# Two adaLN layers with SSD, GLA, HGRN and S5 mixers, MLPs

A Trainium2 kernel in Tile, and a series of changes to it. Each change is traced through the code, then its result is given.

The kernel runs two modulated layers: layer 0 mixes tokens by an SSD scan and gated linear attention, layer 1 by HGRN and S5, each followed by an MLP. Large products go through TensorE as `mm3`, three matmuls on a high and a low part that `wsplit` makes with ScalarE and VectorE or GpSimd from weights loaded on the sync queue. Results land in one-bank PSUM tiles, four slots of `psd` for projections and four of `pss` for the rest, and are evacuated by ScalarE or VectorE. Python generators such as `fill`, `ad` and `s5` are advanced by `step` so that projection work is written between the pieces of the scans. Tracked tile dependences order all reads and writes; each tag's fixed slot count limits how many tiles are live, and slots go out in code order.

## The inputs

The reference program's inputs, by name, type and shape:

~~~text
x: float32 [1, 256, 1024]
c: float32 [1, 1024]
ctx: float32 [1, 256, 1024]
c_ctx: float32 [1024]
ada_w: float32 [2, 1024, 6144]
ada_b: float32 [2, 6144]
norm1_w: float32 [2, 1024]
norm2_w: float32 [2, 1024]
ssd_gla_w_in: float32 [1, 1024, 6208]
ssd_conv_w: float32 [1, 3, 3, 2048]
ssd_conv_b: float32 [1, 2048]
ssd_dt_bias: float32 [1, 2, 16]
ssd_a_log: float32 [1, 2, 16]
ssd_d: float32 [1, 16]
ssd_norm_w: float32 [1, 1024]
gla_gate_w: float32 [1, 2, 16, 512]
gla_gate_b: float32 [1, 2, 512]
gla_norm_w: float32 [1, 128]
ssd_gla_w_out: float32 [1, 2048, 1024]
hgrn_s5_w_in: float32 [1, 1024, 5504]
hgrn_lb_logits: float32 [2, 2, 1024]
hgrn_norm_w: float32 [1, 128]
s5_a_re: float32 [1, 2, 24, 64]
s5_a_im: float32 [1, 2, 24, 64]
s5_log_dt: float32 [1, 2, 24]
s5_b_re: float32 [1, 24, 64, 16]
s5_b_im: float32 [1, 24, 64, 16]
s5_c_re: float32 [1, 24, 16, 64]
s5_c_im: float32 [1, 24, 16, 64]
s5_d: float32 [1, 384]
s5_glu_w: float32 [1, 384, 384]
s5_glu_b: float32 [1, 384]
hgrn_s5_w_out: float32 [1, 1408, 1024]
mlp_w1: float32 [2, 1024, 4096]
mlp_w2: float32 [2, 4096, 1024]
final_norm_w: float32 [1024]
~~~

## The kernel

This version passes the check below. Parts that the changes do not touch are left out, as marked.

~~~python
import math
from contextlib import ExitStack
import numpy as np
import concourse.bass as bass
import concourse.tile as tile
from concourse import mybir
F32 = mybir.dt.float32
F32R = mybir.dt.float32r
I32 = mybir.dt.int32
AF = mybir.ActivationFunctionType
ALU = mybir.AluOpType
MUL, ADD, SUB, MIN, MAX = ALU.mult, ALU.add, ALU.subtract, ALU.min, ALU.max
PSUM = bass.MemoryType.PSUM
P = 128
T = 512
DM = 1024
EPS = 1e-6
RAW, HL = 4, 4
PD, PQ = 4, 4
QB, HB = 3, 12
EB, UB = 2, 2
S5R = 3
CB = 4
NALT = 100
NID = 8
DTM = 11
NF = 2
HACT = 2
ZN = 3, 1, 2, 2
ADN = 0, 6, 11, 0
WA = 0, 1
QP = -2, 1, 2, 5
VP = -2, -1, 0, -1
GP = -1, 0, 4, 6
SP = -2, -1, 1, 3, 3, 5
def emit(tc, A, out):
    nc = tc.nc
    V, S, G, PE, Q = nc.vector, nc.scalar, nc.gpsimd, nc.tensor, nc.sync
    top = ExitStack()
    def pool(name, bufs=1, side=None, stack=top, space=None):
        kw = dict(name=name, bufs=bufs, reuse_waits="tile")
        if side:
            kw["side"] = side
        if space is not None:
            kw["space"] = space
        return stack.enter_context(tc.tile_pool(**kw))
# ... lines 47 to 49 left out
    pd = pool("psd", bufs=PD, space=PSUM)
    pq = pool("pss", bufs=PQ, space=PSUM)
    def tl(p, shape, tag, dt=F32, bufs=None):
        kw = dict(tag=tag, name=tag)
        if bufs is not None:
            kw["bufs"] = bufs
        return p.tile(list(shape), dt, **kw)
    def ps_d():
        return tl(pd, [P, T], "psd")
    def ps_s():
        return tl(pq, [P, T], "pss")
    def act(out_, in_, func, scale=1.0, bias=0.0):
        S.activation(out=out_, in_=in_, func=func, scale=scale, bias=bias)
    def tt(eng, o, a, b, op):
        eng.tensor_tensor(out=o, in0=a, in1=b, op=op)
    def ts(eng, o, a, s1, op0, s2=None, op1=None):
        if op1 is None:
            eng.tensor_scalar(out=o, in0=a, scalar1=s1, scalar2=None, op0=op0)
        else:
            eng.tensor_scalar(out=o, in0=a, scalar1=s1, scalar2=s2, op0=op0, op1=op1)
    def stt(eng, o, a, s, b, op0, op1):
        eng.scalar_tensor_tensor(out=o, in0=a, scalar=s, in1=b, op0=op0, op1=op1)
    def mm(o, l, r, start=True, stop=True):
        PE.matmul(o, lhsT=l, rhs=r, start=start, stop=stop, skip_group_check=True)
    def mm3(o, l, r, start, stop):
        mm(o, l[0], r[0], start, False)
        mm(o, l[0], r[1], False, False)
        mm(o, l[1], r[0], False, stop)
    def tr(o, i, rows=P):
        PE.transpose(o, i, ident[:rows, :rows])
# ... lines 80 to 85 left out
    def asel(o, i, op, fill, base=0, cm=-1, pat=1):
        G.affine_select(out=o, in_=i, pattern=[[pat, P]], compare_op=op, fill=fill, base=base,
                        channel_multiplier=cm)
# ... lines 89 to 96 left out
    def cumsum(o, x, d):
        n = x.shape[0]
        o, x = (t_ if d == 0 else t_[:, ::-1] for t_ in (o, x))
        V.tensor_tensor_scan(out=o, data0=rz[:n], data1=x, initial=0.0, op0=MUL, op1=ADD)
    def rows(ap, pat, **kw):
        return ap.rearrange(pat, **kw)
# ... lines 103 to 116 left out
    def row(dst, ap):
        G.dma_start(out=dst, in_=ap)
# ... lines 119 to 142 left out
    row(dskip, A["ssd_d"].broadcast_to([P, 16]))
    def small_t(src, dst, n):
        ps = ps_s()
        tr(ps[:, :n], src[:n], n)
        V.tensor_copy(dst[:, :n], ps[:, :n])
    def sigmoid_(buf):
        act(buf, buf, AF.Exp, scale=-1.0)
        act(buf, buf, AF.Ln, bias=1.0)
        act(buf, buf, AF.Exp, scale=-1.0)
# ... lines 152 to 158 left out
    def conv_w(tap, m):
        r = tap * 16 + m
        return vC[:, r:r + 1] if r < P else vB[:, 64 + r - P:65 + r - P]
    lo_eng = [V]
    lo_n = [0]
    def wtile(W, k0, kt, c0, n):
        raw = tl(wp, [P, kt, n], "wraw", bufs=RAW)
        Q.dma_start(out=raw, in_=W[k0 * P:(k0 + kt) * P, c0:c0 + n].rearrange("(k p) c -> p k c", p=P))
        return wsplit(raw, kt, n)
    def wsplit(raw, kt, n):
        hi = tl(wp, [P, kt, n], "whi", F32R, bufs=HL)
        lo = tl(wp, [P, kt, n], "wlo", F32R, bufs=HL)
        act(hi, raw, AF.Copy)
        eng = lo_eng[lo_n[0] % len(lo_eng)]
        lo_n[0] += 1
        tt(eng, lo, raw, hi, SUB)
        return hi, lo
    def ada_steps(l, g3, scratch):
        ps = ps_s()
        for k in range(8):
# ... lines 179 to 200 left out
    def ada_all(scratch, *lg):
        for l, g3 in lg:
            yield from ada_steps(l, g3, scratch)
    def step(it, n=1):
        for _ in range(n):
            next(it, None)
    def drain(it):
        for _ in it:
            pass
    def mod_scale(o, l, which, ks):
        j = 8 if which == 1 else 32
        w = vA[:, 96 + 16 * (which - 1) + 8 * l:104 + 16 * (which - 1) + 8 * l]
        for s in range(2):
            stt(V, o[:, ks, s], mod[l][:, j:j + 8, s][:, ks], 1.0, w[:, ks], ADD, MUL)
    HALF = {1: slice(0, 256), 0: slice(256, 512)}
    def norm(pl, src, l, which, t0=0):
        hi = tl(hp, [P, 8, T], "hhi", F32R)
        lo = tl(hp, [P, 8, T], "hlo", F32R)
# ... lines 219 to 222 left out
        def stats(s, eng=None):
# ... lines 224 to 237 left out
            act(r, r, AF.Exp, scale=-0.5)
        def apply(s, ks=slice(0, 8)):
            if ks.start not in have:
                have.add(ks.start)
                mod_scale(scl, l, which, ks)
            a = cut(s)
            for k in range(ks.start, ks.stop):
                xh = tl(pl, [P, 256], "nxh", bufs=3)
                tt(V, xh, src(k, a), rstd[s], MUL)
                sc_, sh_ = scl[:, k, s:s + 1], sh[:, k, s:s + 1]
                act(hi[:, k, a], xh, AF.Identity, scale=sc_, bias=sh_)
                if k % NALT == 0:
                    act(xh, xh, AF.Identity, scale=sc_, bias=sh_)
                else:
                    ts(V, xh, xh, sc_, MUL, sh_, ADD)
                tt(V, lo[:, k, a], xh, hi[:, k, a], SUB)
        return (hi, lo), stats, apply
    def gemm_f(ps, w, xs, first=True, last=True):
        n_ = len(xs)
        for k, x in enumerate(xs):
            mm3(ps, (w[0][:, k], w[1][:, k]), x, first and k == 0, last and k == n_ - 1)
    def by_halves(jobs, mid=None):
        pss = [ps_d() for _ in jobs]
        for s in (1, 0):
            for ps, (w, xs, put) in zip(pss, jobs):
                gemm_f(ps[:, HALF[s]], w, xs(HALF[s]))
                put(s, ps)
            if s == 1 and mid:
                mid()
    def ktiles(x, a=slice(None)):
        return [(x[0][:, k, a], x[1][:, k, a]) for k in range(x[0].shape[1])]
    def gemm_t(W, c0, x, toks, put):
        w = [wtile(W, 4 * i, 4, c0, 256) for i in range(2)]
        for i, pair in enumerate(toks):
            ps = ps_d()
            for j, tok in enumerate(pair):
                t_ = slice(tok * P, (tok + 1) * P)
                for k in range(8):
                    wk = w[k // 4]
                    mm3(ps[:, 256 * j:256 * j + 256], (x[0][:, k, t_], x[1][:, k, t_]),
                        (wk[0][:, k % 4], wk[1][:, k % 4]), k == 0, k == 7)
            put(i, ps)
    xd = tc.dram_tile([8, P, T], F32, name="xd")
    xd2 = tc.dram_tile([8, P, 256], F32, name="xd2")
    acd = tc.dram_tile([2, 16, T], F32, name="acd")
    w1d = tc.dram_tile([2, 2, P, 12, P], F32, name="w1d")
    cld = tc.dram_tile([2, 2, P, 12, P], F32, name="cld")
    kcd = tc.dram_tile([384, 240], F32, name="kcd")
    phd = tc.dram_tile([3, P, 24, 64], F32, name="phd")
    def s5_setup(stack, side, eng):
        pl = pool("s5p", stack=stack, side=side)
# ... lines 289 to 291 left out
        def sm(shape=(P, 24)):
            n_[0] += 1
            return tl(pl, list(shape), f"v{n_[0]}")
# ... lines 295 to 300 left out
        lr = sm((24, 2, 64))
        V.tensor_copy(lr, ld.to_broadcast([24, 2, 64]))
        bs = [sm((P, 12, 16)) for _ in range(2)]
        crow = [[sm((96, 2, 64)) for _ in range(2)] for _ in range(2)]
        for i, n_k in enumerate(("re", "im")):
            src = A["s5_b_" + n_k][0].rearrange("(a t) p c -> t p a c", t=2)
            for t2 in range(2):
# ... lines 308 to 318 left out
        MAGIC = 12582912.0
        def rnd(o, x, c):
            ts(V, o, x, c, MUL)
            ts(V, o, o, MAGIC, ADD)
            ts(V, o, o, -MAGIC, ADD)
        def split(c, bits, n):
            r, parts = c, []
            for _ in range(n - 1):
                e_ = math.floor(math.log2(abs(r))) - bits + 1
                q_ = math.floor(r / 2.0 ** e_) * 2.0 ** e_
                parts.append(q_)
                r -= q_
            return parts + [r]
        def minus_k(r, k, parts):
            for c in parts:
                stt(V, r, k, -c, r, MUL, ADD)
# ... lines 335 to 394 left out
        def cmul(orr, oi, ar, ai, br, bi, shape, nbi=None, eng=eng):
            n_e = int(np.prod(shape))
            names = " ".join(f"x{i}" for i in range(len(shape)))
            dims = {f"x{i}": v_ for i, v_ in enumerate(shape)}
            a_, b_ = (tl(plc, [P, 768], n)[:, :n_e].rearrange(f"p ({names}) -> p {names}", **dims) for n in ("cma", "cmb"))
            tt(eng, a_, ar, br, MUL)
            tt(eng, b_, ai, bi, MUL)
            tt(eng, orr, a_, b_, SUB)
            tt(eng, a_, ar, bi if nbi is None else nbi, MUL)
            tt(eng, b_, ai, br, MUL)
            tt(eng, oi, a_, b_, ADD if nbi is None else SUB)
        def pwr(i, j, n):
            cmul(pw[0][:, :, i + 1:i + 1 + n], pw[1][:, :, i + 1:i + 1 + n],
                 pw[0][:, :, 1:1 + n], pw[1][:, :, 1:1 + n],
                 pw[0][:, :, j:j + 1].to_broadcast([P, 24, n]), pw[1][:, :, j:j + 1].to_broadcast([P, 24, n]),
                 (24, n))
# ... lines 411 to 445 left out
        BB = [tl(pl, [P, 24, 16], f"BB{i}") for i in range(2)]
# ... lines 447 to 466 left out
        for d in range(2):
# ... lines 468 to 477 left out
            for a0 in range(0, 12, 4):
                sl = slice(a0, a0 + 4)
                Wt = [tl(pl, [P, 4, 8, 16], f"wt{i}") for i in range(2)]
                CL = [tl(pl, [P, 4, 9, 16], f"cl{i}") for i in range(2)]
# ... lines 482 to 512 left out
    def s5_run(pl, h, dst):
# ... lines 514 to 516 left out
        def put_u(f):
            def put(s, ps):
                a = HALF[s]
                if s == 0:
                    act(usb[:, f], ps[:, a], AF.Copy)
                V.tensor_copy(uj[:, f, :, a.start // 8:a.stop // 8], ps[:, a].rearrange("p (m j) -> p j m", j=8))
            return put
        by_halves([(wtile(W1i, 0, 8, 5120 + P * f, P), lambda a: ktiles(h, a), put_u(f)) for f in range(3)])
        ud = tc.dram_tile([384, 8, 64], F32, name="ud")
        U = tl(pl, [P, 24, 64], "U")
# ... lines 527 to 587 left out
        for t2 in range(2):
            TT = ring()
# ... lines 590 to 596 left out
        for d in range(2):
            for i in range(2):
                CL = ring()
# ... lines 600 to 699 left out
    xp = pool("x", stack=lx)
    xtm = tl(xp, [P, 4, DM], "xtm")
    lay = ExitStack()
    l0 = pool("l0", stack=lay)
    vtm = tl(l0, [P, 4, DM], "vtm")
    sr = tl(l0, [P, 4, DM], "sr")
    dlr = tl(l0, [P, T], "dlr")
    ssd = ExitStack()
# ... lines 708 to 711 left out
    def dt_proj():
        raw = tl(wp, [P, 8, P], "wraw", bufs=RAW)
        V.memset(raw, 0.0)
        for i, c0 in enumerate((3072, 3088, 5152, 5168)):
            Q.dma_start(out=raw[:, :, 32 * i:32 * i + 16], in_=W0[:, c0:c0 + 16].rearrange("(k p) c -> p k c", p=P))
        w = wsplit(raw, 8, P)
        ps = ps_d()
        gemm_f(ps, w, ktiles(h))
        act(dlr, ps, AF.Copy)
    cv = ExitStack()
    cvp = pool("conv", bufs=CB, stack=cv, side="right")
    for m in order:
        if m in first:
            ps = first[m]
        else:
            w = wtile(W0, 0, 8, 1024 + P * m, P)
            ps = ps_d()
            gemm_f(ps, w, ktiles(h))
        src = tl(cvp, [P, T], "cvs")
        act(src, ps, AF.Copy)
        acc = tl(cvp, [P, T], "cva")
        act(acc, src, AF.Identity, scale=conv_w(4, m), bias=vB[:, m:m + 1])
        stt(V, acc[:, 1:256], src[:, 0:255], conv_w(3, m), acc[:, 1:256], MUL, ADD)
        stt(V, acc[:, 0:255], src[:, 1:256], conv_w(5, m), acc[:, 0:255], MUL, ADD)
        si = src[:, 256:].rearrange("p (r c) -> p r c", c=64)
        ai = acc[:, 256:].rearrange("p (r c) -> p r c", c=64)
        for dr in (-1, 0, 1):
            for dc in (-1, 0, 1):
                if dr == 0 and dc == 0:
                    continue
                ro, ri = slice(max(0, -dr), 4 - max(0, dr)), slice(max(0, dr), 4 - max(0, -dr))
                co, ci = slice(max(0, -dc), 64 - max(0, dc)), slice(max(0, dc), 64 - max(0, -dc))
                stt(V, ai[:, ro, co], si[:, ri, ci], conv_w((dr + 1) * 3 + dc + 1, m), ai[:, ro, co], MUL, ADD)
        if m == DTM:
            dt_proj()
        if m < 4:
            k = 2 * m
            Q.dma_start(out=xd.rearrange("k p t -> p k t")[:, k:k + 2], in_=xT[:, k:k + 2])
        sg = src
        ts(V, sg, acc, -44.0, MAX)
        sigmoid_(sg)
        fin = acc if m < 8 else (bT if m < 12 else cT)[:, m % 4]
        tt(G, fin, acc, sg, MUL)
        if m < 12:
            p2 = ps_s()
            for c in range(4):
                tr(p2[:, c * P:(c + 1) * P], fin[:, c * P:(c + 1) * P])
            dst = xtm[:, :, m * P:(m + 1) * P] if m < 8 else btm[:, :, (m - 8) * P:(m - 7) * P]
            act(dst, p2.rearrange("p (c f) -> p c f", c=4), AF.Copy)
    cv.close()
    x0.close()
    tmp = ExitStack()
# ... lines 764 to 774 left out
    ts(V, w_, dt_f, -1.0, ADD)
    tt(V, w_, e, w_, SUB)
    ts(V, e, e, -0.5, MUL, 1.0, ADD)
    tt(V, w_, w_, e, MUL)
    stt(V, u, u, 0.0, l_, MAX, ADD)
    tt(V, dt_f, u, w_, ADD)
    ea = tl(tp, [64, 1], "ea")
# ... lines 782 to 803 left out
    for d in range(2):
        tot = ps[:, 256 * d:256 * d + 256].rearrange("p (c h) -> p c h", c=4)[:, :, 32 * d:32 * d + 32]
        hs = slice(32 * d, 32 * d + 32)
        tt(V, wts[:, :, hs], tot, acm[:, :, hs], SUB)
        act(etot[:, :, hs], tot, AF.Exp)
    act(wts, wts, AF.Exp)
    tt(V, wts, wts, dtm, MUL)
    act(eac, acm, AF.Exp)
    tt(V, ddt, dtm[:, :, 0:16], dtm[:, :, 32:48], SUB)
    nac = tl(s1, [P, 4, 16], "nac")
    ts(V, nac, acm[:, :, 32:48], -1.0, MUL)
    s2s = ExitStack()
    s2 = pool("ssd2", bufs=2, stack=s2s, side="right")
    def bcol(t, c, lo_, n, w):
        return t[:, c, lo_:lo_ + n].unsqueeze(2).to_broadcast([P, n, w])
    def state(d, c, prev):
        xw = tl(s2, [P, DM], "xw", bufs=1)
        tt(G, xw.rearrange("p (h d) -> p h d", h=16), xtm[:, c].rearrange("p (h d) -> p h d", h=16),
           bcol(wts, c, 32 * d, 16, 64), MUL)
        o = tl(s2, [P, DM], f"H{d}", bufs=2)
        for hf in range(2):
            ps = ps_s()
            for g in range(2):
                gg = 2 * hf + g
                mm(ps[:, 256 * g:256 * g + 256], btm[:, c, gg * P:(gg + 1) * P], xw[:, gg * 256:gg * 256 + 256])
            oh = o[:, hf * T:(hf + 1) * T]
            if prev is None:
                act(oh, ps, AF.Copy)
            else:
                tt(V, oh.rearrange("p (h d) -> p h d", h=8),
                   prev[:, hf * T:(hf + 1) * T].rearrange("p (h d) -> p h d", h=8),
                   bcol(etot, c, 32 * d + 8 * hf, 8, 64), MUL)
                tt(V, oh, oh, ps, ADD)
        return o
    def scan_out(c, hs):
        S_ps = ps_s()
        for g in range(4):
            mm(S_ps[:, g * P:(g + 1) * P], bT[:, g, c * P:(c + 1) * P], cT[:, g, c * P:(c + 1) * P])
        Ssb = tl(s2, [P, 4, P], "Ssb", bufs=1)
        act(Ssb, S_ps.rearrange("p (g i) -> p g i", g=4), AF.Copy)
        sdt = tl(s2, [P, 4, P], "y", bufs=2)
        tt(G, sdt, Ssb, ident.unsqueeze(1).to_broadcast([P, 4, P]), MUL)
        sd = tl(s2, [P, 4, 1], "sd")
        V.tensor_reduce(out=sd, in_=sdt, axis=mybir.AxisListType.X, op=ADD)
        dsk = tl(s2, [P, 4, 4], "dsk")
        tt(V, dsk, dtm[:, c, 32:48].rearrange("p (g h) -> p g h", g=4), sd.to_broadcast([P, 4, 4]), MUL)
        dsk = dsk.rearrange("p g h -> p (g h)")
        tt(V, dsk, dsk, dskip, ADD)
        for hf in range(2):
            yI = ps_s()
            for g in (2 * hf, 2 * hf + 1):
                R = []
# ... lines 856 to 858 left out
                X = tl(s2, [P, 4, P], "X")
                W_ = tl(s2, [P, 4, P], "W")
                for h_ in range(4):
# ... lines 862 to 864 left out
                    else:
                        ts(V, W_[:, h_], mf, ddt[:, c, col:col + 1], MUL, dtm[:, c, 32 + col:33 + col], ADD)
                tt(G, W_, W_, Ssb[:, g].unsqueeze(1).to_broadcast([P, 4, P]), MUL)
                for h_ in range(4):
                    col = 4 * g + h_
                    if h_ < HACT:
                        act(X[:, h_], R[1][:, h_], AF.Identity, bias=nac[:, c, col:col + 1])
                    else:
                        ts(V, X[:, h_], R[1][:, h_], acm[:, c, 32 + col:33 + col], SUB)
                    stt(V, X[:, h_], R[0][:, h_], acm[:, c, col:col + 1], X[:, h_], SUB, MIN)
                act(X, X, AF.Exp)
                tt(V, X, X, W_, MUL)
                for h_ in range(4):
                    hh = 4 * g + h_
                    o_ = (g % 2) * 256 + h_ * 64
                    for q_ in (0, 64):
                        PE.matmul(yI[q_:q_ + 64, o_:o_ + 64], lhsT=X[:, h_, q_:q_ + 64], rhs=xtm[:, c, hh * 64:hh * 64 + 64], start=True, stop=True, skip_group_check=True, tile_position=(0, q_))
                yield
            xs = xtm[:, c, hf * T:(hf + 1) * T]
            xs3 = xs.rearrange("p (h d) -> p h d", h=8)
            tt(G, xs3, xs3, dsk[:, 8 * hf:8 * hf + 8].unsqueeze(2).to_broadcast([P, 8, 64]), MUL)
            tt(V, xs, xs, yI, ADD)
            for d in range(2):
                if hs[d] is None:
                    continue
                yX = ps_s()
                for g in range(2):
                    gg = 2 * hf + g
                    mm(yX[:, 256 * g:256 * g + 256], cT[:, gg, c * P:(c + 1) * P], hs[d][:, gg * 256:gg * 256 + 256])
                t1 = tl(s2, [P, T], "y", bufs=2)
                tt(V, t1.rearrange("p (h d) -> p h d", h=8), yX.rearrange("p (h d) -> p h d", h=8),
                   bcol(eac, c, 32 * d + 8 * hf, 8, 64), MUL)
                tt(G, xs, xs, t1, ADD)
    def silu_ps(pl, ps, tag, bufs):
        sg = tl(pl, [P, T], tag, bufs=bufs)
        ts(V, sg, ps, -44.0, MAX)
        sigmoid_(sg)
        tt(V, sg, sg, ps, MUL)
        return sg
    PAIRS = ((0, 1), (2, 3))
    def two(t):
        return t.rearrange("p (t c) -> p t c", t=2)
    scr = [lambda: tl(s2, [P, T], "y", bufs=2)]
    adn = [0]
    def counted(it):
        for _ in it:
            adn[0] += 1
            yield
    ad = counted(ada_all(lambda: scr[0](), (0, 1), (0, 2)))
    def v_r_proj():
        for ch in range(4):
            def put(i, ps, ch=ch):
                act(vtm[:, 2 * i:2 * i + 2, 256 * ch:256 * ch + 256], two(ps), AF.Copy)
            gemm_t(W0, 4128 + 256 * ch, h, PAIRS, put)
            yield
        for ch in range(4):
            def put(i, ps, ch=ch):
                sg = sr[:, 2 * i:2 * i + 2, 256 * ch:256 * ch + 256]
                ts(V, sg, two(ps), -44.0, MAX)
                sigmoid_(sg)
                tt(V, sg, sg, two(ps), MUL)
            gemm_t(W0, 5184 + 256 * ch, h, PAIRS, put)
            yield
    fill = v_r_proj()
    f1 = state(0, 0, None)
    b1 = state(1, 1, None)
    step(fill)
    def run_out(c, hs):
        for i, _ in enumerate(scan_out(c, hs)):
            if i % 2 == 1:
                step(fill)
    f2 = state(0, 1, f1)
    b2 = state(1, 0, b1)
# ... lines 938 to 946 left out
    def both(gens):
        out_, live = [None, None], [0, 1]
        while live:
            for d in list(live):
                try:
                    next(gens[d])
                except StopIteration as e_:
                    out_[d] = e_.value
                    live.remove(d)
        return out_
    def lin_elem(pl, d, gc, q_, k_, kscal, esc, o0, nm):
        no = 4 - o0
        n = no * P
        cumsum(gc, gc, d)
        yield
        g3 = gc.rearrange("p (c t) -> p c t", t=P)
        last, mid = (P - 1, 63) if d == 0 else (0, 64)
        v3 = lambda t, m=no: t[:, :m * P].rearrange("p (c t) -> p c t", t=P)
        ke = tl(pl, [P, T], "ke", bufs=EB)
        ns = 3 if d == 0 else 4
        tt(V, v3(ke, ns), g3[:, :ns, last:last + 1].to_broadcast([P, ns, P]), g3[:, :ns], SUB)
        yield
        act(ke[:, :ns * P], ke[:, :ns * P], AF.Exp, scale=esc)
        gm = tl(pl, [P, n], "gm", bufs=EB)
        tt(V if o0 else G, v3(gm), g3[:, o0:], g3[:, o0:, mid:mid + 1].to_broadcast([P, no, P]), SUB)
        yield
        if kscal is None:
            tt(V, ke[:, :ns * P], ke[:, :ns * P], k_[:, :ns * P], MUL)
        else:
            stt(V, ke[:, :ns * P], k_[:, :ns * P], kscal, ke[:, :ns * P], MUL, MUL)
        qt = tl(pl, [P, n], nm + "qt", bufs=UB)
        act(qt, gm, AF.Exp, scale=esc)
        yield
        kt = tl(pl, [P, n], nm + "kt", bufs=UB)
        act(kt, gm, AF.Exp, scale=-esc)
        tt(V, qt, q_, qt, MUL)
        yield
        el, em = (tl(pl, [P, 4, 1], n_, bufs=2) for n_ in ("el", "em"))
        act(el, g3[:, :, last:last + 1], AF.Exp, scale=esc)
        act(em, g3[:, :, mid:mid + 1], AF.Exp, scale=esc)
        ps = ps_s()
        for i, c in enumerate((0, 1, 2) if d == 0 else (0, 1, 3)):
            tr(ps[:, i * P:(i + 1) * P], ke[:, c * P:(c + 1) * P])
        kd = tl(pl, [P, 384], nm + "kd", bufs=UB)
        act(kd, ps[:, :384], AF.Copy)
        yield
        kl = k_[:, o0 * P:]
        if kscal is None:
            tt(V, kt, kl, kt, MUL)
# ... lines 996 to 998 left out
        return qt, kt, kd, el, em
    def lin_states(pl, d, kd, el, em, vsl, nh, o0, nm):
        dk = P // nh
        sts, prev = {}, None
# ... lines 1003 to 1020 left out
    def att_pair(att, d, slots):
        for i, (r, kt, qt, c0) in enumerate(slots):
            o = i * P
            A_, B_ = slice(c0, c0 + 64), slice(c0 + 64, c0 + P)
            if d == 0:
                mm(att[0:64, o:o + P], kt[r, A_], qt[r, c0:c0 + P])
                mm(att[64:P, o + 64:o + P], kt[r, B_], qt[r, B_])
            else:
                mm(att[0:64, o:o + 64], kt[r, A_], qt[r, A_])
                mm(att[64:P, o:o + P], kt[r, B_], qt[r, c0:c0 + P])
    def masked(pm, d, att, n):
        a3 = att[:, :n * P].rearrange("p (s i) -> p s i", s=n)
        m = (mf if d == 0 else mb).bitcast(I32).unsqueeze(1)
        if d == 0:
            V.copy_predicated(pm[0:64], m[0:64].to_broadcast([64, n, P]), a3[0:64])
            V.copy_predicated(pm[64:P, :, 64:P], m[64:P, :, 64:P].to_broadcast([64, n, 64]), a3[64:P, :, 64:P])
        else:
            V.copy_predicated(pm[0:64, :, 0:64], m[0:64, :, 0:64].to_broadcast([64, n, 64]), a3[0:64, :, 0:64])
            V.copy_predicated(pm[64:P], m[64:P].to_broadcast([64, n, P]), a3[64:P])
    def new_masks(pl, n):
        pm = [tl(pl, [P, n, P], f"pm{d}") for d in range(2)]
        for d in range(2):
            G.memset(pm[d], 0.0)
        return pm
    def lin_out(pl, pm, units, o_dst):
        n = len(units)
        if n == 2:
            a_ = ps_s()
            att = [a_[:, d * 256:] for d in range(2)]
        else:
            att = [ps_s(), ps_s()]
        for d in range(2):
            att_pair(att[d], d, [u_[d] for u_ in units])
        for d in range(2):
            masked(pm[d], d, att[d], n)
        pa = tl(pl, [P, n, P], "pa", bufs=2)
        tt(G, pa, pm[0], pm[1], ADD)
        o = ps_s()
        for i, u_ in enumerate(units):
            os_ = o[:, i * P:(i + 1) * P]
            inter = [x_ for x_ in u_[3:] if x_ is not None]
            for j, (qd_, s_) in enumerate(inter):
                mm(os_, qd_, s_, j == 0, False)
            mm(os_, pa[:, i], u_[2], not inter, True)
        o_dst(o)
    def rstd_small(t_, n):
        act(t_, t_, AF.Ln, scale=1.0 / n, bias=eps)
        act(t_, t_, AF.Exp, scale=-0.5)
    gla = ExitStack()
    g1 = pool("gla", stack=gla)
    g2 = pool("gla2", bufs=1, stack=gla)
    gw = tl(g1, [P, T], "gw")
    for d in range(2):
        S.dma_start(out=gw[64 + 32 * d:80 + 32 * d], in_=A["gla_gate_w"][0, d])
    pmask = new_masks(g1, 4)
    ssq = tl(g1, [P, 4, 4], "ssqz")
    osq = tl(g1, [P, 4, 8], "osq")
    def z_proj():
        for g in range(4):
            def put(i, ps, g=g):
                sg = silu_ps(g2, ps, "sg", 1)
                ys = xtm[:, 2 * i:2 * i + 2, 256 * g:256 * g + 256]
                tt(G, ys, ys, two(sg), MUL)
                for j in range(2):
                    S.activation(out=sg[:, 256 * j:256 * j + 256], in_=ys[:, j], func=AF.Square,
                                 accum_out=ssq[:, 2 * i + j, g:g + 1])
            gemm_t(W0, 256 * g, h, PAIRS, put)
            yield
        rstd_small(ssq, 256)
        for c in range(4):
            y3 = xtm[:, c].rearrange("p (g f) -> p g f", g=4)
            tt(V, y3, y3, ssq[:, c].unsqueeze(2).to_broadcast([P, 4, 256]), MUL)
        yield
    def vr_z():
        yield from vr
        yield from z_proj()
    fill = vr_z()
    def gla_w(t_):
        return [wtile(W0, 0, 8, c0 + P * t_, P) for c0 in (3104, 3616)]
    def gla_in(t_, ws):
        qk = []
        for w, sc in zip(ws, (0.125, 1.0)):
            ps = ps_d()
            gemm_f(ps, w, ktiles(h))
            d_ = tl(g2, [P, T], "gq" if sc != 1.0 else "gk", bufs=QB)
            act(d_, ps, AF.Copy, scale=sc)
            qk.append(d_)
        def chain(d):
            ps = ps_s()
            b0 = 64 + 32 * d
            mm(ps, gw[b0:b0 + 16, t_ * P:(t_ + 1) * P], dlr[b0:b0 + 16])
            gb = vB[:, 24 + 4 * d + t_:25 + 4 * d + t_]
            e1 = tl(g2, [P, T], "ge1", bufs=2)
            act(e1, ps, AF.Abs, bias=gb)
            yield
            act(e1, e1, AF.Exp, scale=-1.0)
            yield
            act(e1, e1, AF.Ln, bias=1.0)
            lg = tl(g2, [P, T], "gc", bufs=2)
            ts(V, lg, ps, gb, ADD, 0.0, MIN)
            yield
            tt(V, lg, lg, e1, SUB)
            yield
            nm = f"g{d}"
            qt, kt, kd, el, em = yield from lin_elem(g2, d, lg, qk[0], qk[1], None, 1.0 / 16.0, 0, nm)
            sts = yield from lin_states(g2, d, kd, el, em, lambda c, hh: vtm[:, c, (2 * t_ + hh) * P:(2 * t_ + hh + 1) * P],
                                        2, 0, nm)
            return qt, kt, sts
        return both([chain(d) for d in range(2)])
    def gla_out(t_, el_):
        for hh in range(2):
            units = []
            r = slice(64 * hh, 64 * hh + 64)
            hd_ = 2 * t_ + hh
            hs_ = slice(hd_ * P, (hd_ + 1) * P)
            for c in range(4):
                cs_ = slice(c * P, (c + 1) * P)
                un = [(r, el_[0][1], el_[0][0], c * P), (r, el_[1][1], el_[1][0], c * P), vtm[:, c, hs_]]
                for d in range(2):
                    s_ = el_[d][2].get(c)
                    un.append(None if s_ is None else (el_[d][0][r, cs_], s_[r]))
                units.append(un)
            def put(o, hs_=hs_, hd_=hd_):
                o3 = o.rearrange("p (c f) -> p c f", c=4)
                ov = vtm[:, :, hs_]
                act(ov, o3, AF.Copy)
                sq = tl(g2, [P, 4, P], "pa", bufs=2)
                tt(G, sq, ov, ov, MUL)
                tt(G, ov, ov, sr[:, :, hs_], MUL)
                V.tensor_reduce(out=osq[:, :, hd_:hd_ + 1], in_=sq, axis=mybir.AxisListType.X, op=ADD)
                rstd_small(osq[:, :, hd_:hd_ + 1], 128)
                tt(V, ov, ov, osq[:, :, hd_:hd_ + 1].to_broadcast([P, 4, P]), MUL)
            lin_out(g2, pmask, units, put)
    scr[0] = lambda: tl(g2, [P, T], "ge1", bufs=2)
    lo_eng[:] = [V, V, G]
    cur = gla_in(0, gla_w(0))
    wn = gla_w(1)
    for t_ in range(4):
        step(fill, ZN[t_])
        nxt = gla_in(t_ + 1, wn) if t_ < 3 else None
        wn = gla_w(t_ + 2) if t_ < 2 else None
        step(ad, ADN[t_])
        if t_ == 3:
            drain(fill)
            step(ad, max(0, 10 - adn[0]))
        gla_out(t_, cur)
        cur = nxt
    gla.close()
    lo_eng[:] = [V]
    WO = A["ssd_gla_w_out"][0]
    mgs = ExitStack()
    mg = pool("mixg", stack=mgs, side="right")
    scr[0] = lambda: tl(mg, [P, T], "adasb")
    for part, src in enumerate((xtm, vtm)):
        if part == 0:
            mx = [tl(hp, [P, 8, T], n, F32R) for n in ("hhi", "hlo")]
# ... lines 1177 to 1188 left out
        def add_out(m):
            def put(s, ps):
                a = HALF[s]
                stt(V, xT[:, m, a], ps[:, a], mod[0][:, 16 + m, s:s + 1], xT[:, m, a], MUL, ADD)
            return put
# ... lines 1194 to 1212 left out
    def relu2(pl, ps, n, sq_eng):
        r = tl(pl, [P, T], "mr", bufs=2)[:, :n]
        act(r, ps, AF.Relu)
        tt(sq_eng, r, r, r, MUL)
        hi, lo = (tl(pl, [P, n], t, F32R, bufs=HB) for t in ("hidh", "hidl"))
        act(hi, r, AF.Copy)
        tt(V, lo, r, hi, SUB)
        return hi, lo
    def mlp(pl, l, h, x, extra, mid):
        W1, W2 = A["mlp_w1"][l], A["mlp_w2"][l]
        hid = {}
        def up(k):
            w = wtile(W1, 0, 8, k * P, P)
            ps = ps_d()
            gemm_f(ps, w, ktiles(h))
            hid[k] = relu2(pl, ps, T, V)
            step(extra)
        def add_out(m):
            def put(s, ps):
                a = HALF[s]
                stt(V, x[:, m, a], ps[:, a], mod[l][:, 40 + m, s:s + 1], x[:, m, a], MUL, ADD)
            return put
        def keep(k):
            def put(s, ps):
                if s == 0:
                    hid[k] = relu2(pl, ps, T, V)
            return put
# ... lines 1240 to 1261 left out
    def background():
        ad = ada_all(lambda: tl(mp, [P, T], "mr", bufs=2), (1, 0), (1, 1), (1, 2))
        for i in range(30):
            step(s5i)
            yield
            step(ad)
            yield
        for _ in s5i:
            yield
        s5s.close()
    np_ = ExitStack()
    def next_norm():
        n1 = pool("norm", stack=np_)
        r = norm(n1, lambda k, a: xT[:, k, a], 1, 1)
        nn.extend(r)
        r[1](1, G)
        r[2](1)
# ... lines 1279 to 1295 left out
    s5 = s5_run(pool("s5run", stack=sx, side="right"), h, ym)
    lo_eng[:] = [V]
    step(s5)
    hg = ExitStack()
    h1 = pool("hgrn", stack=hg)
    lg_ = vB[:, 32:64].rearrange("p (l r) -> p l r", l=2)
    lbm, lbs, lb, omlb = (tl(h1, [P, 16], n) for n in ("lbm", "lbs", "lb", "omlb"))
    lbe = tl(h1, [P, 2, 16], "lbe")
    tt(V, lbm, lg_[:, 0], lg_[:, 1], MAX)
    for l in range(2):
        tt(V, lbe[:, l], lg_[:, l], lbm, SUB)
    act(lbe, lbe, AF.Exp)
    tt(V, lbs, lbe[:, 0], lbe[:, 1], ADD)
# ... lines 1309 to 1311 left out
    tt(V, lb, lbe[:, 0], lbe[:, 1], ADD)
    tt(V, lb, lb, lbe[:, 0], SUB)
    ts(V, omlb, lb, -1.0, MUL, 1.0, ADD)
    osq = tl(h1, [P, 2, 8], "osq1")
    def q_proj(ch):
        ps = ps_d()
        for mi in range(2):
            w = wtile(W1i, 0, 8, 256 * ch + P * mi, P)
            gemm_f(ps[:, 256 * mi:256 * mi + 256], w, ktiles(hl))
        q_ = qs[:, 2 * ch:2 * ch + 2]
        ts(V, q_, two(ps), -44.0, MAX)
        sigmoid_(q_)
        tt(V, q_, q_, two(ps), MUL)
    def v_proj(ch):
        def put(i, ps):
            act(vtm[:, 2 * i:2 * i + 2, 256 * ch:256 * ch + 256], two(ps), AF.Copy)
        gemm_t(W1i, 1024 + 256 * ch, h, PAIRS, put)
    def g_proj(ch):
        def put(i, ps):
            g_ = sgl[:, :, 256 * ch:256 * ch + 256]
            ts(V, g_, two(ps), -44.0, MAX)
            sigmoid_(g_)
            tt(V, g_, g_, two(ps), MUL)
        gemm_t(W1i, 4096 + 256 * ch, h, ((2, 3),), put)
    def hgrn_in(hd_):
        def chain(d):
            r = 8 * d + hd_
            w = wtile(W1i, 0, 8, 2048 + P * r, P)
            ps = ps_d()
            gemm_f(ps, w, ktiles(h))
            E = tl(h2, [P, T], "hE", bufs=2)
            act(E, ps, AF.Exp, scale=-1.0)
            yield
            ts(V, E, E, 1.8e19, MIN)
            L = tl(h2, [P, T], "hL", bufs=2)
            yield
            act(L, E, AF.Ln, bias=1.0)
            yield
            act(L, L, AF.Exp, scale=-1.0)
            yield
            tt(V, E, E, L, MUL)
            act(L, L, AF.Ln, scale=omlb[:, r:r + 1], bias=lb[:, r:r + 1])
            yield
            nm = f"h{d}"
            qt, kt, kd, el, em = yield from lin_elem(h2, d, L, qs[:, hd_], E, omlb[:, r:r + 1], 1.0, 2, nm)
            hs_ = slice(hd_ * P, (hd_ + 1) * P)
            sts = yield from lin_states(h2, d, kd, el, em, lambda c, _: vtm[:, c, hs_], 1, 2, nm)
            return qt, kt, sts
        return both([chain(d) for d in range(2)])
    def hgrn_out(hd_, res):
        units = []
        hs_ = slice(hd_ * P, (hd_ + 1) * P)
        r = slice(0, P)
        f_, b_ = res
        for c in (2, 3):
            cs_ = slice((c - 2) * P, (c - 1) * P)
            units.append([(r, f_[1], f_[0], (c - 2) * P), (r, b_[1], b_[0], (c - 2) * P), vtm[:, c, hs_],
                          (f_[0][:, cs_], f_[2][c]), (b_[0][:, cs_], b_[2][c])])
        def put(o):
            sq = tl(h2, [P, 2, P], "pa", bufs=2)
            for c in range(2):
                S.activation(out=sq[:, c], in_=o[:, c * P:(c + 1) * P], func=AF.Square,
                             accum_out=osq[:, c, hd_:hd_ + 1])
            rstd_small(osq[:, :, hd_:hd_ + 1], 128)
            for c in range(2):
                stt(V, vtm[:, 2 + c, hs_], o[:, c * P:(c + 1) * P], osq[:, c, hd_:hd_ + 1], sgl[:, c, hs_], MUL, MUL)
        lin_out(h2, pmask, units, put)
    def projs(slot):
        for f_, at in ((q_proj, QP), (v_proj, VP), (g_proj, GP)):
            for ch in range(4):
                if at[ch] == slot:
                    f_(ch)
        for a_ in SP:
            if a_ == slot:
                step(s5)
    projs(-2)
    projs(-1)
    h2 = pool("hgrn2", bufs=1, stack=hg)
    pmask = new_masks(h2, 2)
    lo_eng[:] = [V, V, G]
    def y_out(b):
        w = wtile(WO, 8, 3, 256 * b, 256)
        for i in range(2):
            gemm_f(po[b][:, HALF[1 - i]], [w_[:, :, i * P:(i + 1) * P] for w_ in w], ktiles(ym), i == 0, False)
    cur = hgrn_in(0)
    WO = A["hgrn_s5_w_out"][0]
    for hd_ in range(8):
        projs(hd_)
        nxt = hgrn_in(hd_ + 1) if hd_ < 7 else None
        if hd_ == 7:
            drain(s5)
            po = [ps_d() for _ in range(4)]
            for b in range(4):
                y_out(b)
        hgrn_out(hd_, cur)
        cur = nxt
    hg.close()
# ... lines 1409 to 1414 left out
    def head_out(f):
        ps = ps_s()
        for c in range(2):
            tr(ps[:, c * P:(c + 1) * P], vtm[:, 2 + c, f * P:(f + 1) * P])
        act(mx[0][:, f], ps[:, :256], AF.Copy, scale=vB[:, 97:98])
        stt(V, mx[1][:, f], ps[:, :256], vB[:, 97:98], mx[0][:, f], MUL, SUB)
# ... lines 1421 to 1493 left out
_INS = ['x', 'c', 'ctx', 'c_ctx', 'ada_w', 'ada_b', 'norm1_w', 'norm2_w', 'ssd_gla_w_in', 'ssd_conv_w', 'ssd_conv_b',
# ... lines 1495 to 1497 left out
def kernel(**inputs):
# ... lines 1499 to 1502 left out
    for name in _INS:
        a = np.ascontiguousarray(inputs[name])
        arrays[f"in_{name}_dram"] = a
        A[name] = nc.dram_tensor(f"in_{name}_dram", a.shape, mybir.dt.from_np(a.dtype), kind="ExternalInput").ap()
    out = nc.dram_tensor("out_0_dram", (1, 256, DM), F32, kind="ExternalOutput").ap()
# ... lines 1508 to 1512 left out
~~~

## The check

Each version is built for the chip and then run in the instruction-level simulator with its race detector on. The run must end, and the outputs must be finite and agree with the reference within bounds. A version can fail by a data race (a PSUM bank conflict among them), a semaphore race, a deadlock, NaN or inf, wrong values, a read of memory that it has not written, or a refusal by the build. The simulator fills memory that was never written with NaN and refuses most reads of bytes that still belong to an earlier tile. Tile gives a tile its slot at its first write; tiles of one tag take their slots in the order in which the code first writes them, while other ready work may be reordered; a deadlock over slots is found when the kernel is built.

## Change 1, to the kernel above

~~~diff
--- before.py
+++ after.py
@@ -1143,16 +1143,14 @@
             def put(o, hs_=hs_, hd_=hd_):
                 o3 = o.rearrange("p (c f) -> p c f", c=4)
                 ov = vtm[:, :, hs_]
-                act(ov, o3, AF.Copy)
                 sq = tl(g2, [P, 4, P], "pa", bufs=2)
-                tt(G, sq, ov, ov, MUL)
-                tt(G, ov, ov, sr[:, :, hs_], MUL)
-                V.tensor_reduce(out=osq[:, :, hd_:hd_ + 1], in_=sq, axis=mybir.AxisListType.X, op=ADD)
+                for c in range(4):
+                    S.activation(out=sq[:, c], in_=o3[:, c], func=AF.Square, accum_out=osq[:, c, hd_:hd_ + 1])
+                tt(V, ov, o3, sr[:, :, hs_], MUL)
                 rstd_small(osq[:, :, hd_:hd_ + 1], 128)
                 tt(V, ov, ov, osq[:, :, hd_:hd_ + 1].to_broadcast([P, 4, P]), MUL)
             lin_out(g2, pmask, units, put)
     scr[0] = lambda: tl(g2, [P, T], "ge1", bufs=2)
-    lo_eng[:] = [V, V, G]
     cur = gla_in(0, gla_w(0))
     wn = gla_w(1)
     for t_ in range(4):
~~~

In `gla_out`, `put` drops the copy of `o3` into `vtm`, takes the squares and their sums by ScalarE with `accum_out`, multiplies by `sr` straight from PSUM on VectorE, and `lo_eng` is no longer set to `[V, V, G]` before the GLA loop. Two things are to be checked: whether each `osq` element holds its own chunk's full sum when `rstd_small` reads it, and whether `vtm` is overwritten only after the matmuls that read it.

`for c in range(4)` issues four ScalarE `Square` activations. Each reads the 128 columns of `o3[:, c]` and names its own destination, `accum_out=osq[:, c, hd_:hd_ + 1]`. With `hd_` from 0 to 7, the 32 elements of `osq` have one accumulating writer each. `ssq` in `z_proj` is filled by `accum_out` with no printed clearing, so the sum replaces what was there. `rstd_small` reads exactly these four elements with divisor 128, and its dependence on all four writers holds it back.

`tt(V, ov, o3, sr[:, :, hs_], MUL)` is now the first write over `vtm[:, :, hs_]`. It reads all four chunks of `o`, whose closing writers are `mm(os_, pa[:, i], u_[2], not inter, True)`, the matmuls that read those `vtm` columns. Waiting for `o` therefore waits for them, and the tracked dependence on `vtm` holds the write behind the earlier reads of those columns that `gla_in` makes through `lin_states`. `gla_in(t_ + 1)` uses the columns of the next two heads, which are disjoint. `o3` is the only PSUM input. `wsplit` indexes `lo_eng` modulo its length, so the list left in place still names an engine.

Verdict: it passes the check.

Result: the version passed the check.

## Change 2, to the kernel above

~~~diff
--- before.py
+++ after.py
@@ -30,8 +30,8 @@
 ADN = 0, 6, 11, 0
 WA = 0, 1
 QP = -2, 1, 2, 5
-VP = -2, -1, 0, -1
-GP = -1, 0, 4, 6
+VP = -2, -1, -1, 0
+GP = -1, 0, 3, 4
 SP = -2, -1, 1, 3, 3, 5
 def emit(tc, A, out):
     nc = tc.nc
@@ -267,16 +267,18 @@
     def ktiles(x, a=slice(None)):
         return [(x[0][:, k, a], x[1][:, k, a]) for k in range(x[0].shape[1])]
     def gemm_t(W, c0, x, toks, put):
-        w = [wtile(W, 4 * i, 4, c0, 256) for i in range(2)]
-        for i, pair in enumerate(toks):
-            ps = ps_d()
-            for j, tok in enumerate(pair):
+        pss = [ps_d() for _ in toks]
+        for hf in range(2):
+            w = [wtile(W, 4 * hf + 2 * i, 2, c0, T) for i in range(2)]
+            for i, tok in enumerate(toks):
                 t_ = slice(tok * P, (tok + 1) * P)
-                for k in range(8):
-                    wk = w[k // 4]
-                    mm3(ps[:, 256 * j:256 * j + 256], (x[0][:, k, t_], x[1][:, k, t_]),
-                        (wk[0][:, k % 4], wk[1][:, k % 4]), k == 0, k == 7)
-            put(i, ps)
+                for k in range(4):
+                    kk = 4 * hf + k
+                    mm3(pss[i], (x[0][:, kk, t_], x[1][:, kk, t_]),
+                        (w[k // 2][0][:, k % 2], w[k // 2][1][:, k % 2]), kk == 0, kk == 7)
+                if hf == 1:
+                    put(i, pss[i])
+            yield
     xd = tc.dram_tile([8, P, T], F32, name="xd")
     xd2 = tc.dram_tile([8, P, 256], F32, name="xd2")
     acd = tc.dram_tile([2, 16, T], F32, name="acd")
@@ -901,9 +903,7 @@
         sigmoid_(sg)
         tt(V, sg, sg, ps, MUL)
         return sg
-    PAIRS = ((0, 1), (2, 3))
-    def two(t):
-        return t.rearrange("p (t c) -> p t c", t=2)
+    ALL = (0, 1, 2, 3)
     scr = [lambda: tl(s2, [P, T], "y", bufs=2)]
     adn = [0]
     def counted(it):
@@ -912,19 +912,16 @@
             yield
     ad = counted(ada_all(lambda: scr[0](), (0, 1), (0, 2)))
     def v_r_proj():
-        for ch in range(4):
+        for ch in range(2):
+            c5 = slice(T * ch, T * ch + T)
+            yield from gemm_t(W0, 4128 + T * ch, h, ALL, lambda i, ps: act(vtm[:, i, c5], ps, AF.Copy))
+        for ch in range(2):
             def put(i, ps, ch=ch):
-                act(vtm[:, 2 * i:2 * i + 2, 256 * ch:256 * ch + 256], two(ps), AF.Copy)
-            gemm_t(W0, 4128 + 256 * ch, h, PAIRS, put)
-            yield
-        for ch in range(4):
-            def put(i, ps, ch=ch):
-                sg = sr[:, 2 * i:2 * i + 2, 256 * ch:256 * ch + 256]
-                ts(V, sg, two(ps), -44.0, MAX)
+                sg = sr[:, i, T * ch:T * ch + T]
+                ts(V, sg, ps, -44.0, MAX)
                 sigmoid_(sg)
-                tt(V, sg, sg, two(ps), MUL)
-            gemm_t(W0, 5184 + 256 * ch, h, PAIRS, put)
-            yield
+                tt(V, sg, sg, ps, MUL)
+            yield from gemm_t(W0, 5184 + T * ch, h, ALL, put)
     fill = v_r_proj()
     f1 = state(0, 0, None)
     b1 = state(1, 1, None)
@@ -1076,16 +1073,15 @@
     ssq = tl(g1, [P, 4, 4], "ssqz")
     osq = tl(g1, [P, 4, 8], "osq")
     def z_proj():
-        for g in range(4):
-            def put(i, ps, g=g):
+        for ch in range(2):
+            def put(i, ps, ch=ch):
                 sg = silu_ps(g2, ps, "sg", 1)
-                ys = xtm[:, 2 * i:2 * i + 2, 256 * g:256 * g + 256]
-                tt(G, ys, ys, two(sg), MUL)
+                ys = xtm[:, i, T * ch:T * ch + T]
+                tt(G, ys, ys, sg, MUL)
                 for j in range(2):
-                    S.activation(out=sg[:, 256 * j:256 * j + 256], in_=ys[:, j], func=AF.Square,
-                                 accum_out=ssq[:, 2 * i + j, g:g + 1])
-            gemm_t(W0, 256 * g, h, PAIRS, put)
-            yield
+                    S.activation(out=sg[:, 256 * j:256 * j + 256], in_=ys[:, 256 * j:256 * j + 256], func=AF.Square,
+                                 accum_out=ssq[:, i, 2 * ch + j:2 * ch + j + 1])
+            yield from gemm_t(W0, T * ch, h, ALL, put)
         rstd_small(ssq, 256)
         for c in range(4):
             y3 = xtm[:, c].rearrange("p (g f) -> p g f", g=4)
@@ -1319,20 +1315,22 @@
             w = wtile(W1i, 0, 8, 256 * ch + P * mi, P)
             gemm_f(ps[:, 256 * mi:256 * mi + 256], w, ktiles(hl))
         q_ = qs[:, 2 * ch:2 * ch + 2]
-        ts(V, q_, two(ps), -44.0, MAX)
+        p2 = ps.rearrange("p (t c) -> p t c", t=2)
+        ts(V, q_, p2, -44.0, MAX)
         sigmoid_(q_)
-        tt(V, q_, q_, two(ps), MUL)
-    def v_proj(ch):
-        def put(i, ps):
-            act(vtm[:, 2 * i:2 * i + 2, 256 * ch:256 * ch + 256], two(ps), AF.Copy)
-        gemm_t(W1i, 1024 + 256 * ch, h, PAIRS, put)
-    def g_proj(ch):
-        def put(i, ps):
-            g_ = sgl[:, :, 256 * ch:256 * ch + 256]
-            ts(V, g_, two(ps), -44.0, MAX)
-            sigmoid_(g_)
-            tt(V, g_, g_, two(ps), MUL)
-        gemm_t(W1i, 4096 + 256 * ch, h, ((2, 3),), put)
+        tt(V, q_, q_, p2, MUL)
+    def v_proj():
+        for ch in range(2):
+            c5 = slice(T * ch, T * ch + T)
+            yield from gemm_t(W1i, 1024 + T * ch, h, ALL, lambda i, ps: act(vtm[:, i, c5], ps, AF.Copy))
+    def g_proj():
+        for ch in range(2):
+            def put(i, ps, ch=ch):
+                g_ = sgl[:, i, T * ch:T * ch + T]
+                ts(V, g_, ps, -44.0, MAX)
+                sigmoid_(g_)
+                tt(V, g_, g_, ps, MUL)
+            yield from gemm_t(W1i, 4096 + T * ch, h, (2, 3), put)
     def hgrn_in(hd_):
         def chain(d):
             r = 8 * d + hd_
@@ -1376,11 +1374,13 @@
             for c in range(2):
                 stt(V, vtm[:, 2 + c, hs_], o[:, c * P:(c + 1) * P], osq[:, c, hd_:hd_ + 1], sgl[:, c, hs_], MUL, MUL)
         lin_out(h2, pmask, units, put)
+    vg = v_proj(), g_proj()
     def projs(slot):
-        for f_, at in ((q_proj, QP), (v_proj, VP), (g_proj, GP)):
-            for ch in range(4):
-                if at[ch] == slot:
-                    f_(ch)
+        for ch in range(4):
+            if QP[ch] == slot:
+                q_proj(ch)
+        for it, at in zip(vg, (VP, GP)):
+            step(it, at.count(slot))
         for a_ in SP:
             if a_ == slot:
                 step(s5)
~~~

`gemm_t` becomes a generator over 512-column blocks that yields after each half of the contraction, and its callers and the `VP` and `GP` schedules are adapted. Two things are to be checked: whether the `psd` buffers in `pss` held across a yield can be finished whatever `ps_d()` and `wtile` calls come between, and whether `vtm`, `sr` and `sgl` are fully written before `gla_in`, `gla_out`, `hgrn_in` and `hgrn_out` read them.

`pss = [ps_d() for _ in toks]` with `ALL` takes four `psd` tiles, and `PD` is 4. The `yield` is inside `for hf in range(2)`, so control leaves after `kk` 0 to 3 with all four open. A block yields twice and `ZN[0]` is 3, so either `gla_in(0, gla_w(0))` or `gla_in(1, wn)` is written mid-block.

Take `gla_in(1, wn)`. Its `ps = ps_d()` needs a `psd` slot, which only the block's second half can release. That half starts with `wtile` and needs a `whi` slot; `HL` is 4. `gla_w(1)` holds two until the waiting `gemm_f` reads them. `gla_w(2)`, written before the next `step(fill, ZN[t_])`, holds two until the later `gla_in(2, wn)`. The circle closes. One projection earlier, the pairs are `gla_w(0)` and `gla_w(1)`.

At the second place, `VP` and `GP` put each block's `put` before its readers. But `projs(-1)` leaves `v_proj` mid-block with four tiles before `g_proj` and `hgrn_in(0)`, the same fault. The GLA loop is written earlier and stops first.

Verdict: it deadlocks.

Result: the version deadlocked.

~~~text
DeadlockException: Deadlock detected!
Tile xtm_4271 (needed by I-4272, InstDMACopy from kernel.py::1184) is waiting for a slot of tag 'xtm' (without tag= or offset=, a tile's tag is its name) of pool 'x' (bufs=1); all of that tag's slots are held by xtm_533.
Tile psd_3127 (needed by I-3128, InstMatmult from kernel.py::73) is waiting for a slot of tag 'psd' (without tag= or offset=, a tile's tag is its name) of pool 'psd' (bufs=4); all of that tag's slots are held by psd_3063, psd_3064, psd_3065, psd_3066.
Tile whi_3387 (needed by I-3389, InstActivation from kernel.py::62) is waiting for a slot of tag 'whi' (without tag= or offset=, a tile's tag is its name) of pool 'weights' (bufs=4); all of that tag's slots are held by whi_2893, whi_2899, whi_3289, whi_3295.
[cut]
~~~

## Change 3, to the kernel above

~~~diff
--- before.py
+++ after.py
@@ -894,7 +894,7 @@
                 t1 = tl(s2, [P, T], "y", bufs=2)
                 tt(V, t1.rearrange("p (h d) -> p h d", h=8), yX.rearrange("p (h d) -> p h d", h=8),
                    bcol(eac, c, 32 * d + 8 * hf, 8, 64), MUL)
-                tt(G, xs, xs, t1, ADD)
+                tt(V, xs, xs, t1, ADD)
     def silu_ps(pl, ps, tag, bufs):
         sg = tl(pl, [P, T], tag, bufs=bufs)
         ts(V, sg, ps, -44.0, MAX)
@@ -968,7 +968,7 @@
         yield
         act(ke[:, :ns * P], ke[:, :ns * P], AF.Exp, scale=esc)
         gm = tl(pl, [P, n], "gm", bufs=EB)
-        tt(V if o0 else G, v3(gm), g3[:, o0:], g3[:, o0:, mid:mid + 1].to_broadcast([P, no, P]), SUB)
+        tt(V, v3(gm), g3[:, o0:], g3[:, o0:, mid:mid + 1].to_broadcast([P, no, P]), SUB)
         yield
         if kscal is None:
             tt(V, ke[:, :ns * P], ke[:, :ns * P], k_[:, :ns * P], MUL)
~~~

The addition of `t1` to `xs` in `scan_out` and the subtraction that writes `gm` in `lin_elem` go to VectorE in every case. Two things are to be checked: whether the `y` slots of `t1` are still released in an order that lets later `y` tiles be written, and whether the `gm` slots, with `EB` of two, still turn over for both interleaved chains.

`t1 = tl(s2, [P, T], "y", bufs=2)` is written by VectorE from `yX` and `eac`, and its only reader is the next line, `tt(V, xs, xs, t1, ADD)`. The other input, `xs`, was last written by `tt(V, xs, xs, yI, ADD)` or by the add of the preceding `d`. Neither input is a later `y` tile, so once `t1` is written its add can run, and the slot is released with it. The tracked dependence on `t1` and `xs` orders the two VectorE instructions.

`V if o0 else G` chose GpSimd only for `o0` 0, the GLA chains. `gm` has one writer and two readers, `act(qt, gm, AF.Exp, scale=esc)` and the `kt` activation. `both` alternates the chains, so `EB` of two gives each one slot. A third `gm`, in the next `gla_in`, waits for chain 0's `kt` activation. That `kt` has `UB` of two slots, and the older one is last read in the `gla_out` written before the `gla_in` that reuses it. Every wait points backward in the code, so both slots turn over.

Verdict: it passes the check.

Result: the version passed the check.

## Change 4, to the kernel above

~~~diff
--- before.py
+++ after.py
@@ -818,7 +818,7 @@
         return t[:, c, lo_:lo_ + n].unsqueeze(2).to_broadcast([P, n, w])
     def state(d, c, prev):
         xw = tl(s2, [P, DM], "xw", bufs=1)
-        tt(G, xw.rearrange("p (h d) -> p h d", h=16), xtm[:, c].rearrange("p (h d) -> p h d", h=16),
+        tt(V, xw.rearrange("p (h d) -> p h d", h=16), xtm[:, c].rearrange("p (h d) -> p h d", h=16),
            bcol(wts, c, 32 * d, 16, 64), MUL)
         o = tl(s2, [P, DM], f"H{d}", bufs=2)
         for hf in range(2):
@@ -842,7 +842,7 @@
         Ssb = tl(s2, [P, 4, P], "Ssb", bufs=1)
         act(Ssb, S_ps.rearrange("p (g i) -> p g i", g=4), AF.Copy)
         sdt = tl(s2, [P, 4, P], "y", bufs=2)
-        tt(G, sdt, Ssb, ident.unsqueeze(1).to_broadcast([P, 4, P]), MUL)
+        tt(V, sdt, Ssb, ident.unsqueeze(1).to_broadcast([P, 4, P]), MUL)
         sd = tl(s2, [P, 4, 1], "sd")
         V.tensor_reduce(out=sd, in_=sdt, axis=mybir.AxisListType.X, op=ADD)
         dsk = tl(s2, [P, 4, 4], "dsk")
~~~

The multiplications that write `xw` in `state` and `sdt` in `scan_out` move from GpSimd to VectorE. Two things are to be checked: whether the single `xw` slot can be freed by the earlier matmuls without waiting on VectorE work queued behind the next `xw` write, and whether `sdt`, in the `y` slots shared with `t1` and `scr`, is complete when `tensor_reduce` reads it and is released afterwards.

`xw` has `bufs=1`, one writer and four readers: the `mm` calls over `hf` and `g`. The next `state` writes `xw` when those four matmuls are done. They fill two `pss` tiles out of `PQ` 4. Whatever held those slots before is evacuated by instructions written ahead, such as `act(oh, ps, AF.Copy)` for `f1` and `b1` or `tt(V, oh, oh, ps, ADD)` for `f2` and `b2`. So the VectorE write of the next `xw` waits only on its inputs `xtm` and `wts` and on matmuls and evacuations, all of earlier lines, and no VectorE work behind it is needed.

`sdt` takes a `y` slot of two and is written by VectorE from `Ssb` and `ident`; `V.tensor_reduce(out=sd, in_=sdt, ...)` reads it next. "VectorE: DVE Perf Modes" of the Trainium skill says the drain alone does not make such a same-engine read safe; the tracked dependence on `sdt` supplies the semaphore wait. That reduction is the only reader and needs no other `y` tile, so the slot is released with it, ahead of the `t1` tiles written further down. Both inputs of each moved product start at partition 0.

Verdict: it passes the check.

Result: the version passed the check.

## Change 5, to the kernel above

~~~diff
--- before.py
+++ after.py
@@ -1054,7 +1054,7 @@
         for d in range(2):
             masked(pm[d], d, att[d], n)
         pa = tl(pl, [P, n, P], "pa", bufs=2)
-        tt(G, pa, pm[0], pm[1], ADD)
+        tt(V, pa, pm[0], pm[1], ADD)
         o = ps_s()
         for i, u_ in enumerate(units):
             os_ = o[:, i * P:(i + 1) * P]
@@ -1080,7 +1080,7 @@
             def put(i, ps, g=g):
                 sg = silu_ps(g2, ps, "sg", 1)
                 ys = xtm[:, 2 * i:2 * i + 2, 256 * g:256 * g + 256]
-                tt(G, ys, ys, two(sg), MUL)
+                tt(V, ys, ys, two(sg), MUL)
                 for j in range(2):
                     S.activation(out=sg[:, 256 * j:256 * j + 256], in_=ys[:, j], func=AF.Square,
                                  accum_out=ssq[:, 2 * i + j, g:g + 1])
~~~

The sum of the two masked attention tiles into `pa` in `lin_out` and the product of `ys` and `sg` in `z_proj` move from GpSimd to VectorE. Two things are to be checked: whether `pa` is formed after both `copy_predicated` passes and before `pm` is rewritten, and whether the `ys` product has finished reading `sg` before the `Square` activations overwrite that single buffer.

`masked(pm[d], d, att[d], n)` runs for both `d` before the sum, two `copy_predicated` calls each, so four VectorE writes into `pm[0]` and `pm[1]` precede `tt(V, pa, pm[0], pm[1], ADD)`. The sum reads both tiles whole and so depends on all four, and on the zeros from `new_masks`. The next `lin_out` rewrites `pm` through `masked`, which must wait for that read. `pa` has two slots shared with `sq`; in the sequence `pa`, `sq`, `pa` the third needs the first one's slot, released by the `mm(os_, pa[:, i], ...)` calls written before it.

`sg` has one buffer. `silu_ps` finishes it with `tt(V, sg, sg, ps, MUL)`, then `tt(V, ys, ys, two(sg), MUL)` reads it. Each `Square` takes `in_=ys[:, j]`, the output of that product, so it waits for the product's completion, by which time `sg` has been read. The two activations then write the two 256-column halves. The next `silu_ps` clamp waits for both, and they wait only on work written earlier, so no circle forms.

Verdict: it passes the check.

Result: the version passed the check.
